# A change to a kernel

A Trainium2 kernel in Tile for eight cores. Each change is traced through the code before it is run; then its result is given, and at the end why.

## The reference

~~~python
import jax, jax.numpy as jnp
from jax import lax
import numpy as np
D_MODEL = 2048
BATCH = 1
SEQ = 512
DEPTH = 1
CHUNK = 64
QUERY_BLOCK = 128
D_MIX = D_MODEL
SB_WIDTH = D_MIX // 2
SB_HEADS = 8
SB_HEAD_DIM = SB_WIDTH // SB_HEADS
GLA_VALUE_WIDTH = D_MIX - SB_WIDTH
GLA_HEADS = 4
GLA_KEY_WIDTH = GLA_VALUE_WIDTH // 2
GLA_HEAD_K = GLA_KEY_WIDTH // GLA_HEADS
GLA_HEAD_V = GLA_VALUE_WIDTH // GLA_HEADS
GLA_GATE_RANK = 16
GLA_GATE_TAU = 16.0
NORM_EPS = 1e-6
SPLIT_SIZES = (SB_WIDTH, SB_WIDTH, SB_WIDTH, SB_WIDTH,
               GLA_KEY_WIDTH, GLA_KEY_WIDTH, GLA_VALUE_WIDTH,
               GLA_VALUE_WIDTH, GLA_GATE_RANK)
IN_WIDTH = sum(SPLIT_SIZES)
kernel_name = "hybrid_stickbreaking_gla_block"
def rms_norm(x, gain):
    xf = x.astype(jnp.float32)
    y = xf * lax.rsqrt(jnp.mean(xf * xf, axis=-1, keepdims=True) + NORM_EPS)
    return (y * gain.astype(jnp.float32)).astype(x.dtype)
def to_heads(t, n_heads):
    b, s, w = t.shape
    return t.reshape(b, s, n_heads, w // n_heads).transpose(0, 2, 1, 3)
def from_heads(t):
    b, h, s, d = t.shape
    return t.transpose(0, 2, 1, 3).reshape(b, s, h * d)
def stick_breaking_attention(q, k, v):
    _, _, s_len, d = q.shape
    scale = d ** -0.5
    outs = []
    for i in range(s_len // QUERY_BLOCK):
        start = i * QUERY_BLOCK
        end = start + QUERY_BLOCK
        qb = q[:, :, start:end].astype(jnp.float32)
        kb = k[:, :, :end].astype(jnp.float32)
        vb = v[:, :, :end].astype(jnp.float32)
        z = jnp.einsum('bhqd,bhkd->bhqk', qb, kb) * scale
        t_idx = start + jnp.arange(QUERY_BLOCK)[:, None]
        s_idx = jnp.arange(end)[None, :]
        mask = s_idx < t_idx
        log_fail = jnp.where(mask, jax.nn.log_sigmoid(-z), 0.0)
        later = lax.cumsum(log_fail, axis=3, reverse=True) - log_fail
        w = jnp.where(mask, jnp.exp(jax.nn.log_sigmoid(z) + later), 0.0)
        outs.append(jnp.einsum('bhqk,bhkd->bhqd', w, vb))
    return jnp.concatenate(outs, axis=2).astype(v.dtype)
def gated_linear_attention(q, k, v, log_alpha):
    b, h, s_len, dk = q.shape
    dv = v.shape[-1]
    n_c = s_len // CHUNK
    qf = (q.astype(jnp.float32) * dk ** -0.5).reshape(b, h, n_c, CHUNK, dk)
    kf = k.astype(jnp.float32).reshape(b, h, n_c, CHUNK, dk)
    vf = v.astype(jnp.float32).reshape(b, h, n_c, CHUNK, dv)
    cum = jnp.cumsum(log_alpha.astype(jnp.float32).reshape(b, h, n_c, CHUNK, dk), axis=3)
    q_dec = qf * jnp.exp(cum)
    k_inv = kf * jnp.exp(-cum)
    scores = jnp.einsum('bhncd,bhned->bhnce', q_dec, k_inv)
    causal = jnp.arange(CHUNK)[None, :] <= jnp.arange(CHUNK)[:, None]
    scores = jnp.where(causal, scores, 0.0)
    o_intra = jnp.einsum('bhnce,bhnev->bhncv', scores, vf)
    cum_last = cum[:, :, :, -1:, :]
    kv = jnp.einsum('bhncd,bhncv->bhndv', kf * jnp.exp(cum_last - cum), vf)
    chunk_decay = jnp.exp(cum_last[:, :, :, 0, :])
    def step(state, inp):
        dec, kv_c = inp
        return dec[..., None] * state + kv_c, state
    init = jnp.zeros((b, h, dk, dv), jnp.float32)
    _, states = lax.scan(step, init, (jnp.moveaxis(chunk_decay, 2, 0), jnp.moveaxis(kv, 2, 0)))
    states = jnp.moveaxis(states, 0, 2)
    o_inter = jnp.einsum('bhncd,bhndv->bhncv', q_dec, states)
    return (o_intra + o_inter).reshape(b, h, s_len, dv).astype(v.dtype)
def setup_float32(seed: int = 0) -> dict:
    key = jax.random.key(0)
    ks = jax.random.split(key, 11)
    f32 = jnp.float32
    x = jax.random.normal(ks[0], (BATCH, SEQ, D_MODEL), f32)
    norm_gain = 1.0 + 0.02 * jax.random.normal(ks[1], (DEPTH, D_MODEL), f32)
    w_in = jax.random.normal(ks[2], (DEPTH, D_MODEL, IN_WIDTH), f32) * D_MODEL ** -0.5
    sb_q_gain = 1.0 + 0.02 * jax.random.normal(ks[3], (DEPTH, SB_HEAD_DIM), f32)
    sb_k_gain = 1.0 + 0.02 * jax.random.normal(ks[4], (DEPTH, SB_HEAD_DIM), f32)
    sb_o_gain = 1.0 + 0.02 * jax.random.normal(ks[5], (DEPTH, SB_WIDTH), f32)
    gla_w_alpha = jax.random.normal(ks[6], (DEPTH, GLA_GATE_RANK, GLA_KEY_WIDTH), f32) * GLA_GATE_RANK ** -0.5
    gla_b_alpha = 0.1 * jax.random.normal(ks[7], (DEPTH, GLA_KEY_WIDTH), f32)
    gla_o_gain = 1.0 + 0.02 * jax.random.normal(ks[8], (DEPTH, GLA_VALUE_WIDTH), f32)
    w_out = jax.random.normal(ks[9], (DEPTH, D_MIX, D_MODEL), f32) * (0.5 * D_MIX ** -0.5)
    return {"x": x, "norm_gain": norm_gain, "w_in": w_in, "sb_q_gain": sb_q_gain,
            "sb_k_gain": sb_k_gain, "sb_o_gain": sb_o_gain, "gla_w_alpha": gla_w_alpha,
            "gla_b_alpha": gla_b_alpha, "gla_o_gain": gla_o_gain, "w_out": w_out}
def reference_float32(x, norm_gain, w_in, sb_q_gain, sb_k_gain, sb_o_gain, gla_w_alpha,
              gla_b_alpha, gla_o_gain, w_out):
    offsets = np.cumsum(SPLIT_SIZES)[:-1].tolist()
    for layer in range(DEPTH):
        h = rms_norm(x, norm_gain[layer])
        proj = jnp.einsum('bsd,de->bse', h, w_in[layer])
        (sb_q, sb_k, sb_v, sb_g, gl_q, gl_k, gl_v, gl_g, gl_lr) = jnp.split(proj, offsets, axis=-1)
        q = rms_norm(to_heads(sb_q, SB_HEADS), sb_q_gain[layer])
        k = rms_norm(to_heads(sb_k, SB_HEADS), sb_k_gain[layer])
        v = to_heads(sb_v, SB_HEADS)
        a_out = stick_breaking_attention(q, k, v)
        a_out = rms_norm(a_out, sb_o_gain[layer].reshape(SB_HEADS, 1, SB_HEAD_DIM))
        a_out = from_heads(a_out) * jax.nn.silu(sb_g)
        gate_logits = jnp.einsum('bsr,rk->bsk', gl_lr, gla_w_alpha[layer]) + gla_b_alpha[layer]
        log_alpha = jax.nn.log_sigmoid(gate_logits.astype(jnp.float32)) / GLA_GATE_TAU
        b_out = gated_linear_attention(to_heads(gl_q, GLA_HEADS), to_heads(gl_k, GLA_HEADS),
                                       to_heads(gl_v, GLA_HEADS), to_heads(log_alpha, GLA_HEADS))
        b_out = rms_norm(b_out, gla_o_gain[layer].reshape(GLA_HEADS, 1, GLA_HEAD_V))
        b_out = from_heads(b_out) * jax.nn.silu(gl_g)
        mixed = jnp.concatenate([a_out, b_out], axis=-1)
        x = x + jnp.einsum('bse,ed->bsd', mixed, w_out[layer]).astype(x.dtype)
    return x
_drawn_inputs = setup_float32
def setup_float32(seed=0):
    import zlib
    import numpy as np
    out = dict(_drawn_inputs(seed))
    spreads = {}
    factors = {'norm_gain': 5.157,
     'sb_q_gain': 8.0,
     'sb_k_gain': 8.0,
     'sb_o_gain': 8.0,
     'gla_b_alpha': 6.373,
     'gla_o_gain': 8.0}
    for name, (base, spread) in spreads.items():
        noise = np.random.default_rng([zlib.crc32(name.encode()), seed]).standard_normal(out[name].shape)
        drawn = base * np.exp(spread * noise) if base else spread * noise
        out[name] = __import__('jax').numpy.asarray(drawn.astype(out[name].dtype))
    for name, factor in factors.items():
        out[name] = (out[name] * factor).astype(out[name].dtype)
    return out
def setup_inputs():
    return {k: jnp.asarray(v).astype(jnp.bfloat16) for k, v in setup_float32(0).items()}
def reference(**inputs):
    out = reference_float32(**{k: v.astype(jnp.float32) for k, v in inputs.items()})
    return jax.tree.map(lambda v: v.astype(jnp.bfloat16), out)
~~~

## The kernel

This version passes the check below.

~~~python
from concourse import mybir, bass
from concourse.libnrt import PhysicalAddress, get_dma_mask_from_physical, logical_to_physical_core_id
BF = mybir.dt.bfloat16
FH = mybir.dt.float16
F32 = mybir.dt.float32
AF = mybir.ActivationFunctionType
OP = mybir.AluOpType
NODE = 128
CH = [(0, 0, 256), (0, 256, 512), (1, 0, 256), (1, 256, 512)]
NSEM = 10 + 2 * len(CH)
EPS = 1e-6
def input_shard_spec():
    return {"x": (None, "hbm", None), "w_out": (None, None, ("core_a", "core_b"))}
def inst(i):
    return getattr(i, "ins", i)
def phys_table(nid):
    return [logical_to_physical_core_id(l, nid, trn_type="TRN2") for l in range(NODE)]
def arms(tc, engines=(mybir.EngineType.Pool,)):
    same = phys_table(0) == phys_table(1)
    for arm in tc.SwitchCoreId(list(engines), n=NODE if same else 4 * NODE):
        tab = phys_table(arm.node_id_4 & 1)
        me = arm.pa.phys
        lg = tab.index(me)
        rank = lg % 8
        base = lg - rank
        yield rank, me, [tab[base + r] for r in range(8)]
def mask_to(me, dst, n, skip=0):
    full = get_dma_mask_from_physical(me, dst)
    es = [e for e in range(16) if full >> e & 1][skip:skip + n]
    assert len(es) == n
    return sum(1 << e for e in es)
def xfer(me, dst, n, src, dap, sem, skip=0):
    pa = PhysicalAddress.from_phys(dst)
    return bass.RemoteDMATransfer(
        dma_engine_mask=mask_to(me, dst, n, skip), srcs=[src],
        dsts=[bass.Dst(dap, rid=pa.rid, pnc=pa.pnc, write_sem=sem.sem)],
        alu_op=bass.HOSTGEN_ALU_COPY)
def kernel(tc, ins, outs):
    nc = tc.nc
    x = ins["x"][0]
    w_in = ins["w_in"][0].rearrange("(k p) c -> p k c", p=128)
    w_out = ins["w_out"][0].rearrange("(k p) c -> p k c", p=128)
    out = outs[0][0]
    pid = nc.sync.partition_id()
    hid = pid // 2
    V, A, G, T, S = nc.vector, nc.scalar, nc.gpsimd, nc.tensor, nc.sync
    PE = mybir.EngineType.PE
    with tc.tile_pool(name="cst", bufs=1) as cst, tc.tile_pool(name="big", bufs=1) as big, \
            tc.tile_pool(name="wk", bufs=8) as wk, \
            tc.tile_pool(name="ps", bufs=8, space=bass.MemoryType.PSUM) as psp:
        def ps(shape=(128, 512), dt=F32):
            return psp.tile(list(shape), dt, tag="ps", name="ps")
        def M(o, l, r, st, sp):
            T.matmul(o, l, r, start=st, stop=sp, skip_group_check=True)
        def c(j):
            return slice(128 * j, 128 * j + 128)
        allG = big.tile([128, 2, 8, 128], BF, name="allG")
        allS = big.tile([128, 2, 8, 128], BF, name="allS")
        stat2 = big.tile([2, 512], BF, name="stat2")
        gqk = big.tile([128, 2, 512], FH, name="gqk")
        sqk = big.tile([128, 2, 512], FH, name="sqk")
        xTp = big.tile([128, 2, 16, 128], FH, name="xTp")
        rsp = cst.tile([128, 2], F32, name="rsp")
        fin = big.tile([128, 4, 2048], BF, name="fin")
        grow = cst.tile([16, 128], BF, name="grow")
        A.dma_start(out=grow[:], in_=ins["norm_gain"][0].rearrange("(k p) -> k p", p=128))
        A.preload_act_table_set("natural_log_exp_and_others")
        xt = big.tile([128, 2, 2048], BF, name="xt")
        wsv = big.tile([128, 16, 128], BF, name="wsv")
        wgv = big.tile([128, 16, 144], BF, name="wgv")
        w_qk = big.tile([128, 16, 256], BF, name="w_qk")
        qkoff = hid * 256 + (pid % 2) * 1024
        S.dma_start(out=xt[:, 0, 0:1024], in_=x[0:128, 0:1024])
        S.dma_start(out=xt[:, 0, 1024:2048], in_=x[0:128, 1024:2048])
        S.dma_start(out=xt[:, 1, :], in_=x[128:256, :])
        S.dma_start(out=w_qk[:, 0:8, :], in_=w_in[:, 0:8, bass.ds(qkoff, 256)])
        S.dma_start(out=w_qk[:, 8:16, :], in_=w_in[:, 8:16, bass.ds(qkoff, 256)])
        prow = cst.tile([5, 128], BF, name="prow")
        walp = cst.tile([16, 128], BF, name="walp")
        for j, (nm, off) in enumerate([("sb_q_gain", None), ("sb_k_gain", None), ("gla_b_alpha", hid * 128),
                                       ("sb_o_gain", pid * 128), ("gla_o_gain", pid * 128)]):
            src = ins[nm][0]
            src = src if off is None else src[bass.ds(off, 128)]
            S.dma_start(out=prow[j:1 + j, :], in_=src.rearrange("(o p) -> o p", o=1))
        S.dma_start(out=walp[:], in_=ins["gla_w_alpha"][0][:, bass.ds(hid * 128, 128)])
        wo = big.tile([128, 16, 512], BF, name="wo")
        xres = big.tile([128, 2, 512], BF, name="xres")
        negm = cst.tile([128, 4, 128], BF, name="negm")
        V.memset(negm[:], 0.0)
        idb = cst.tile([128, 128], BF, name="idb")
        G.memset(idb[:], 1.0)
        G.affine_select(out=idb[:], in_=idb[:], pattern=[[-1, 128]], compare_op=OP.is_equal, fill=0.0,
                        base=0, channel_multiplier=1)
        zw = cst.tile([128, 512], BF, name="zw")
        V.memset(zw[:], 0.0)
        onesb = cst.tile([128, 128], BF, name="onesb")
        V.memset(onesb[:], 1.0)
        onesh = cst.tile([128, 128], FH, name="onesh")
        V.memset(onesh[:], 1.0)
        onesm = cst.tile([128, 128], BF, name="onesm")
        V.memset(onesm[:], 1.0 / 128)
        onec = cst.tile([128, 1], BF, name="onec")
        V.memset(onec[:], 1.0 / 256)
        negone = cst.tile([128, 128], BF, name="negone")
        V.memset(negone[:], -1.0)
        gmask = cst.tile([128, 128], F32, name="gmask")
        V.memset(gmask[:], 1.0)
        cmask = cst.tile([128, 512], F32, name="cmask")
        epsc = cst.tile([128, 1], F32, name="epsc")
        V.memset(epsc[:], EPS)
        with tc.collective(replica_groups=[list(range(8))],
                           shared_outs=[allG[:], allS[:], stat2[:], fin[:], gqk[:], sqk[:], xTp[:], rsp[:]], sems=NSEM) as cc, \
                tc.manual_schedule(engines={PE, mybir.EngineType.DVE}):
            s_stat, s_qk, s_sqk, s_r = cc.sems[0:4]
            s_x, s_G, s_S = cc.sems[4:6], cc.sems[6:8], cc.sems[8:10]
            s_F = [cc.sems[10:10 + len(CH)], cc.sems[10 + len(CH):10 + 2 * len(CH)]]
            vodd = V.partition_id() % 2
            pw = ps()
            for _ in range(5):
                M(pw[:], zw[:, 0:128], zw[:], True, True)
            pp = ps((128, 16), BF)
            T.transpose(pp[:], grow[:], idb[0:16, 0:16])
            gainT = cst.tile([128, 16], BF, name="gainT")
            V.tensor_copy(gainT[:], pp[:])
            xTo = big.tile([128, 2, 16, 128], FH, name="xTo")
            xT = big.tile([128, 4, 16, 128], FH, name="xT")
            rso = cst.tile([128, 2], F32, name="rso")
            rstd = cst.tile([128, 4], F32, name="rstd")
            ssq = cst.tile([128, 2], F32, name="ssq")
            RB = big.tile([128, 512], F32, name="RB")
            sv = [big.tile([128, 128], BF, name=f"sv{i}") for i in range(4)]
            gv = [big.tile([128, 144], BF, name=f"gv{i}") for i in range(4)]
            lrT = big.tile([16, 512], BF, name="lrT")
            def xpose(i):
                for hf in range(2):
                    p = ps((128, 8, 128), BF)
                    for k in range(8):
                        kk = hf * 8 + k
                        T.transpose(p[:, k, :], xt[:, i, kk * 128:kk * 128 + 128], idb[:])
                    ev = V.tensor_tensor(xTo[:, i, hf * 8:hf * 8 + 8, :], p[:],
                                         gainT[:, hf * 8:hf * 8 + 8].unsqueeze(2).to_broadcast([128, 8, 128]), OP.mult)
                A.activation(wo[:, 0:4, :].rearrange("p a b -> p (a b)"), xt[:, i, :], AF.Square, accum_out=ssq[:, i:i + 1])
                return ev
            def vproj(i, w, dst, n):
                pv = ps()
                for k in range(16):
                    M(pv[:, 0:n], xT[:, i, k, :], w[:, k, :], k == 0, k == 15)
                A.activation(dst[i][:], pv[:, 0:n], AF.Copy, scale=rstd[:, i:i + 1])
            def proj(p, w, ks=range(16)):
                for k in ks:
                    M(p[:], w[:, k, :], xT[:, :, k, :], k == 0, k == 15)
            pqk = [ps(), ps()]
            def qkproj(i, ks):
                src = xTo if i < 2 else xTp
                for h in range(2):
                    for k in ks:
                        M(pqk[h][:, c(i)], w_qk[:, k, c(h)], src[:, i % 2, k, :], k == 0, k == 15)
            k0, k1 = range(0, 8), range(8, 16)
            xpose(0)
            gate_ev = xpose(1)
            A.activation(rso[:], ssq[:], AF.Ln, bias=epsc[:], scale=1.0 / 2048)
            A.activation(rso[:], rso[:], AF.Exp, scale=-0.5)
            for rank, me, ph in arms(tc):
                for i in range(2):
                    for hf in range(2):
                        hs = slice(hf * 8, hf * 8 + 8)
                        cc.remote_dma_fused([xfer(me, ph[rank ^ 1], 16, xTo[:, i, hs, :], xTp[:, i, hs, :], s_x[i])])
                cc.remote_dma_fused([xfer(me, ph[rank ^ 1], 1, rso[:], rsp[:], s_r)])
            cc.wait_inc(s_x[0], 32, acquire=[xTp[:, 0]])
            cc.wait_inc(s_x[1], 32, acquire=[xTp[:, 1]])
            cc.wait_inc(s_r, 1, acquire=[rsp[:]])
            nu = cst.tile([128, 128], BF, name="nu")
            G.affine_select(out=nu[:], in_=negone[:], pattern=[[-1, 128]], compare_op=OP.is_gt, fill=0.0,
                            base=0, channel_multiplier=1)
            G.affine_select(out=negm[:], in_=negm[:], pattern=[[0, 4], [1, 128]], compare_op=OP.is_gt, fill=-1e20,
                            base=0, channel_multiplier=-1)
            G.affine_select(out=gmask[:], in_=gmask[:], pattern=[[1, 128]], compare_op=OP.is_ge, fill=0.0,
                            base=0, channel_multiplier=-1)
            G.memset(gmask[0:64, 64:128], 0.0)
            G.memset(cmask[:], 1.0)
            G.memset(cmask[:].rearrange("p (n c) -> p n c", c=64)[:, :, 0:1], 0.0)
            def late_dma(t, src, after):
                wi = S.dma_start(out=t, in_=src)
                tc.add_manual_dep(inst(wi), inst(after).name,
                                  mybir.DependencyInfo(mybir.DependencyClass.Sync, mybir.DependencyReason.DATA),
                                  reason="loads follow the pair exchange")
            def load_w(name, off, after):
                t = big.tile([128, 16, 128], BF, name=name)
                late_dma(t[:], w_in[:, :, bass.ds(off, 128)], after)
                return t
            late_dma(wgv[:, :, 0:128], w_in[:, :, bass.ds(pid * 128 + 5120, 128)], gate_ev)
            late_dma(wgv[:, :, 128:144], w_in[:, :, 7168:7184], gate_ev)
            w_glx = load_w("w_glx", hid * 128 + (pid % 2) * 512 + 4096, gate_ev)
            late_dma(wsv[:], w_in[:, :, bass.ds(pid * 128 + 2048, 128)], gate_ev)
            w_sbg = load_w("w_sbg", pid * 128 + 3072, gate_ev)
            qkproj(0, k0)
            qkproj(0, k1)
            qkproj(1, k0)
            qkproj(1, k1)
            qkproj(2, range(16))
            qkproj(3, range(16))
            V.tensor_copy(xT[:, bass.ds(vodd * 2, 2), :, :], xTo[:])
            def norm1(p):
                sq = wk.tile([128, 512], BF, tag="sq", name="sq", bufs=3)
                A.activation(sq[:], p[:], AF.Square)
                return sq
            pb = ps()
            for i in range(4):
                dg = wk.tile([128, 128], FH, tag="dg", name="dg", bufs=4)
                V.tensor_scalar(dg[:], idb[:], (rso, rsp)[i // 2][:, i % 2:i % 2 + 1], None, OP.mult)
                M(pb[:, c(i)], onesh[:], dg[:], True, True)
            V.tensor_copy(xT[:, bass.ds(2 - vodd * 2, 2), :, :], xTp[:])
            V.tensor_copy(rstd[:, bass.ds(vodd * 2, 2)], rso[:])
            V.tensor_copy(rstd[:, bass.ds(2 - vodd * 2, 2)], rsp[:])
            RBl = wk.tile([128, 512], F32, tag="t", name="RBl")
            V.tensor_copy(RBl[:], pb[:])
            raw = [wk.tile([128, 512], F32, tag="t", name="raw") for _ in range(2)]
            sq = [None] * 2
            for h in range(2):
                V.tensor_tensor(raw[h][:], pqk[h][:], RBl[:], OP.mult)
                sq[h] = norm1(raw[h])
            V.tensor_copy(RB[:, bass.ds(vodd * 256, 256)], RBl[:, 0:256])
            V.tensor_copy(RB[:, bass.ds(256 - vodd * 256, 256)], RBl[:, 256:512])
            vproj(0, wgv, gv, 144)
            vproj(1, wgv, gv, 144)
            qx = big.tile([128, 2, 512], FH, name="qx")
            for h in range(2):
                pm = ps()
                M(pm[:], onesm[:], sq[h][:], True, True)
                f = wk.tile([128, 512], F32, tag="t", name="f")
                A.activation(f[:], pm[:], AF.Ln, bias=epsc[:])
                A.activation(f[:], f[:], AF.Exp, scale=-0.5)
                qxi = V.tensor_tensor(qx[:, h, :], raw[h][:], f[:], OP.mult)
            w_glg = load_w("w_glg", pid * 128 + 6144, qxi)
            ppb = ps((128, 5), BF)
            T.transpose(ppb[:], prow[:], idb[0:5, 0:5])
            prmf = cst.tile([128, 5], F32, name="prmf")
            V.tensor_copy(prmf[:], ppb[:])
            qg, kg, balp, sbog, glog = (prmf[:, j:j + 1] for j in range(5))
            qgs = cst.tile([128, 1], F32, name="qgs")
            V.tensor_scalar(qgs[:], qg, kg, 128.0 ** -0.5, OP.mult, OP.mult)
            for rank, me, ph in arms(tc):
                o = rank % 2
                cc.remote_dma_fused([xfer(me, ph[rank - o + h], 4, qx[:, h, 256 * j:256 * j + 256],
                                          sqk[:, o, 256 * (o ^ j):256 * (o ^ j) + 256], s_sqk, skip=8 * h + 4 * j)
                                     for h in range(2) for j in range(2)])
            cc.wait_inc(s_sqk, 16, acquire=[sqk[:]])
            for i in (2, 3):
                vproj(i, wgv, gv, 144)
            px = ps()
            proj(px, w_glx, range(0, 4))
            pl = ps((16, 512), BF)
            for i in range(4):
                T.transpose(pl[:, c(i)], gv[i][:, 128:144], idb[:])
            V.tensor_copy(lrT[:], pl[:])
            proj(px, w_glx, range(4, 8))
            pL = ps()
            M(pL[:], walp[:], lrT[:], True, True)
            proj(px, w_glx, range(8, 16))
            na = wk.tile([128, 512], F32, tag="t", name="na")
            A.activation(na[:], pL[:], AF.Abs, bias=balp)
            A.activation(na[:], na[:], AF.Exp, scale=-1.0)
            A.activation(na[:], na[:], AF.Ln, bias=1.0)
            la = wk.tile([128, 512], F32, tag="t", name="la")
            V.tensor_scalar(la[:], pL[:], balp, 0.0, OP.add, OP.min)
            gx = big.tile([128, 512], FH, name="gx")
            qn = sqk[:, 0, :]
            kn = big.tile([128, 512], FH, name="kn")
            V.tensor_scalar(kn[:], sqk[:, 1, :], qgs[:], None, OP.mult)
            gxi = V.tensor_tensor(gx[:], px[:], RB[:], OP.mult)
            for r0, r1 in ((0, 8), (8, 16)):
                late_dma(wo[:, r0:r1, :], w_out[:, r0:r1, :], gxi)
            late_dma(xres[:], x[:, bass.ds((pid // 2) * 512, 512)].rearrange("(t p) c -> p t c", p=128), gxi)
            for rank, me, ph in arms(tc):
                o = rank % 2
                cc.remote_dma_fused([xfer(me, ph[d], 8, gx[:], gqk[:, o, :], s_qk, skip=8 * j)
                                     for j, d in enumerate([rank, rank ^ 1])])
            cc.wait_inc(s_qk, 16, acquire=[gqk[:]])
            V.tensor_tensor(la[:], la[:], na[:], OP.subtract)
            cum = wk.tile([128, 512], F32, tag="t", name="cum")
            V.tensor_tensor_scan(cum[:], cmask[:], la[:], 0.0, OP.mult, OP.add)
            Ep = big.tile([128, 512], F32, name="Ep")
            Em = big.tile([128, 512], F32, name="Em")
            A.activation(Em[:], cum[:], AF.Exp, scale=-1.0 / 16)
            A.activation(Ep[:], cum[:], AF.Exp, scale=1.0 / 16)
            dec = Ep[:].rearrange("p (n c) -> p n c", c=64)[:, :, 63:64]
            zD, zE, zF = ps(), ps(), ps()
            M(zD[:], idb[:], negm[:].rearrange("p a b -> p (a b)"), True, False)
            for j in range(4):
                M(zD[:, c(j)], kn[:, c(j)], qn[:, c(j)], False, True)
            M(zE[:, 0:384], kn[:, c(0)], qn[:, 128:512], True, True)
            M(zE[:, 384:512], kn[:, c(2)], qn[:, 384:512], True, True)
            M(zF[:, 0:256], kn[:, c(1)], qn[:, 256:512], True, True)
            ki = big.tile([128, 512], BF, name="ki")
            V.tensor_tensor(ki[:], gqk[:, 1, :], Em[:], OP.mult)
            kd = big.tile([128, 512], BF, name="kd")
            V.tensor_tensor(kd[:].rearrange("p (n c) -> p n c", c=64), ki[:].rearrange("p (n c) -> p n c", c=64),
                            dec.to_broadcast([128, 8, 64]), OP.mult)
            qd = big.tile([128, 512], BF, name="qd")
            V.scalar_tensor_tensor(qd[:], gqk[:, 0, :], 128.0 ** -0.5, Ep[:], OP.mult, OP.mult)
            nl, ls = [], []
            for z, n in ((zD, 512), (zE, 512), (zF, 256)):
                a = wk.tile([128, 512], F32, tag="t", name="a")
                A.activation(a[:, 0:n], z[:, 0:n], AF.Abs)
                A.activation(a[:, 0:n], a[:, 0:n], AF.Exp, scale=-1.0)
                A.activation(a[:, 0:n], a[:, 0:n], AF.Ln, bias=1.0)
                t1 = big.tile([128, 512], BF, name=f"nl{len(nl)}")
                t2 = big.tile([128, 512], BF, name=f"ls{len(nl)}")
                V.scalar_tensor_tensor(t1[:, 0:n], z[:, 0:n], 0.0, a[:, 0:n], OP.max, OP.add)
                V.scalar_tensor_tensor(t2[:, 0:n], z[:, 0:n], 0.0, a[:, 0:n], OP.min, OP.subtract)
                nl.append(t1)
                ls.append(t2)
            for i in range(4):
                vproj(i, wsv, sv, 128)
            def gate1(p):
                g = wk.tile([128, 512], F32, tag="t", name="g")
                V.tensor_tensor(g[:], p[:], RB[:], OP.mult)
                V.tensor_scalar(g[:], g[:], -40.0, None, OP.max)
                return g
            def gate2(g, nm):
                e = wk.tile([128, 512], F32, tag="t", name="e")
                A.activation(e[:], g[:], AF.Exp, scale=-1.0)
                A.activation(e[:], e[:], AF.Ln, bias=1.0)
                A.activation(e[:], e[:], AF.Exp, scale=-1.0)
                sg = big.tile([128, 512], F32, name=nm)
                V.tensor_tensor(sg[:], g[:], e[:], OP.mult)
                return sg
            pg = ps()
            proj(pg, w_sbg, range(0, 8))
            pT = ps((128, 4, 128), BF)
            for j in range(4):
                T.transpose(pT[:, j, :], kd[:, c(j)], idb[:])
            kdT = big.tile([128, 4, 128], BF, name="kdT")
            A.activation(kdT[:], pT[:], AF.Copy)
            psc = ps()
            for j in range(4):
                M(psc[:, c(j)], ki[:, c(j)], qd[:, c(j)], True, True)
            sT = big.tile([128, 4, 128], BF, name="sT")
            V.tensor_tensor(sT[:], psc[:].rearrange("p (a b) -> p a b", a=4),
                            gmask[:].unsqueeze(1).to_broadcast([128, 4, 128]), OP.mult)
            proj(pg, w_sbg, range(8, 16))
            gS = gate1(pg)
            pkv = [ps(), ps()]
            for n in range(7):
                b = n % 2
                M(pkv[b][:, c(n // 2)], kdT[64 * b:64 * b + 64, n // 2, :], gv[n // 2][64 * b:64 * b + 64, 0:128],
                  True, True)
            St = [None] + [big.tile([128, 128], BF, name=f"St{n}") for n in range(1, 8)]
            A.activation(St[1][:], pkv[0][:, 0:128], AF.Copy)
            for n in range(1, 7):
                V.scalar_tensor_tensor(St[n + 1][:], St[n][:], dec[:, n, :], pkv[n % 2][:, c(n // 2)], OP.mult, OP.add)
            D, E, F = nl
            PD, PE_, PF = ps(), ps(), ps()
            M(PD[:], nu[:], D[:], True, False)
            M(PD[:], idb[:], ls[0][:], False, True)
            M(PE_[:], nu[:], E[:], True, False)
            M(PE_[:, 0:128], negone[:], D[:, c(1)], False, False)
            M(PE_[:, 128:384], negone[:], F[:, 0:256], False, False)
            M(PE_[:, 128:256], negone[:], D[:, c(2)], False, False)
            M(PE_[:, 256:384], negone[:], E[:, 384:512], False, False)
            M(PE_[:, 256:384], negone[:], D[:, c(3)], False, False)
            M(PE_[:, 384:512], negone[:], D[:, c(3)], False, False)
            M(PE_[:], idb[:], ls[1][:], False, True)
            M(PF[:, 0:256], nu[:], F[:, 0:256], True, False)
            M(PF[:, 0:128], negone[:], D[:, c(2)], False, False)
            M(PF[:, 128:256], negone[:], E[:, 384:512], False, False)
            M(PF[:, 128:256], negone[:], D[:, c(3)], False, False)
            M(PF[:, 0:256], idb[:], ls[2][:, 0:256], False, True)
            w = []
            for P_, n in ((PD, 512), (PE_, 512), (PF, 256)):
                t = big.tile([128, 512], BF, name=f"w{len(w)}")
                A.activation(t[:, 0:n], P_[:, 0:n], AF.Exp)
                w.append(t)
            wD, wE, wF = w
            sgS = gate2(gS, "sgS")
            ph_ = [ps(), ps()]
            def glg(h, ks):
                for k in ks:
                    M(ph_[h][:, 0:256], w_glg[:, k, :], xT[:, h:4:2, k, :], k == 0, k == 15)
            glg(0, range(0, 4))
            po = ps()
            M(po[:, c(0)], sv[0][:], wD[:, c(0)], True, True)
            M(po[:, 128:512], sv[0][:], wE[:, 0:384], True, False)
            M(po[:, c(1)], sv[1][:], wD[:, c(1)], False, True)
            M(po[:, 256:512], sv[1][:], wF[:, 0:256], False, False)
            M(po[:, c(2)], sv[2][:], wD[:, c(2)], False, True)
            M(po[:, c(3)], sv[2][:], wE[:, 384:512], False, False)
            M(po[:, c(3)], sv[3][:], wD[:, c(3)], False, True)
            sqo = norm1(po)
            pO = ps()
            for j in range(4):
                M(pO[:, c(j)], gv[j][:, 0:128], sT[:, j, :], True, False)
                for n in (2 * j, 2 * j + 1):
                    if n:
                        M(pO[:, 64 * n:64 * n + 64], St[n][:], qd[:, 64 * n:64 * n + 64], False, True)
            gsq = norm1(pO)
            glg(0, range(4, 7))
            pm = ps()
            M(pm[:], onesm[:], sqo[:], True, True)
            glg(0, range(7, 10))
            pst = ps((1, 512))
            M(pst[:], onec[:], gsq[:], True, True)
            glg(0, range(10, 16))
            gm = wk.tile([128, 512], F32, tag="t", name="gm")
            V.scalar_tensor_tensor(gm[:], po[:], sbog, sgS[:], OP.mult, OP.mult)
            strow = big.tile([1, 512], BF, name="strow")
            V.tensor_copy(strow[:], pst[:])
            for rank, me, ph in arms(tc):
                o = rank % 2
                cc.remote_dma_fused([xfer(me, ph[d], 1, strow[:], stat2[o:o + 1, :], s_stat, skip=j)
                                     for j, d in enumerate([rank, rank ^ 1])])
            cc.wait_inc(s_stat, 2, acquire=[stat2[:]])
            f = wk.tile([128, 512], F32, tag="t", name="f")
            A.activation(f[:], pm[:], AF.Ln, bias=epsc[:])
            A.activation(f[:], f[:], AF.Exp, scale=-0.5)
            def tl(t, h):
                return t[:].rearrange("p (b a f) -> p a b f", a=2, f=128)[:, h]
            mixS = big.tile([128, 2, 4, 2, 128], BF, name="mixS")
            def dup(t, h):
                V.tensor_copy(t[:, h, 1], t[:, h, 0])
                V.tensor_copy(t[:, h, 2:4], t[:, h, 0:2])
            def send(dst, src, h, sem):
                return cc.remote_dma_broadcast_einops(dst[:, h], src[:, h].rearrange("p d b f -> p (d b f)"),
                                                      remote_sem=sem[h], rearrange="R p (S f) -> S p R f")
            V.tensor_tensor(mixS[:, 0, 0], tl(gm, 0), tl(f, 0), OP.mult)
            A.activation(mixS[:, 0, 1:4], mixS[:, 0, 0].unsqueeze(1).to_broadcast([128, 3, 2, 128]), AF.Copy)
            cc.wait_inc(s_S[0], send(allS, mixS, 0, s_S), acquire=[allS[:, 0]])
            fS = f
            gh = wk.tile([128, 512], F32, tag="t", name="g")
            eh = wk.tile([128, 512], F32, tag="t", name="e")
            def gevac(h):
                V.tensor_tensor(tl(gh, h), ph_[h][:, 0:256].rearrange("p (b f) -> p b f", f=128), tl(RB, h), OP.mult)
                V.tensor_scalar(tl(gh, h), tl(gh, h), -40.0, None, OP.max)
            og = wk.tile([128, 512], F32, tag="t", name="og")
            mixG = big.tile([128, 2, 4, 2, 128], BF, name="mixG")
            def gprod(h):
                V.scalar_tensor_tensor(tl(og, h), tl(pO, h), glog, tl(gh, h), OP.mult, OP.mult)
            def gln(h):
                A.activation(tl(eh, h), tl(gh, h), AF.Exp, scale=-1.0)
                A.activation(tl(eh, h), tl(eh, h), AF.Ln, bias=1.0)
            def gexp(h):
                V.scalar_tensor_tensor(tl(eh, h), tl(f, h), 0.5, tl(eh, h), OP.mult, OP.add)
                A.activation(tl(eh, h), tl(eh, h), AF.Exp, scale=-1.0)
            gevac(0)
            gln(0)
            V.tensor_tensor(mixS[:, 1, 0], tl(gm, 1), tl(fS, 1), OP.mult)
            dup(mixS, 1)
            incS = send(allS, mixS, 1, s_S)
            gprod(0)
            glg(1, range(0, 8))
            pms = ps()
            M(pms[:], onesb[0:2, :], stat2[:], True, True)
            glg(1, range(8, 16))
            f = wk.tile([128, 512], F32, tag="t", name="f")
            A.activation(tl(f, 0), tl(pms, 0), AF.Ln, bias=epsc[:])
            gexp(0)
            gevac(1)
            V.tensor_tensor(mixG[:, 0, 0], tl(og, 0), tl(eh, 0), OP.mult)
            dup(mixG, 0)
            cc.wait_inc(s_S[1], incS, acquire=[allS[:, 1]])
            cc.wait_inc(s_G[0], send(allG, mixG, 0, s_G), acquire=[allG[:, 0]])
            A.activation(tl(f, 1), tl(pms, 1), AF.Ln, bias=epsc[:])
            gln(1)
            gprod(1)
            gexp(1)
            V.tensor_tensor(mixG[:, 1, 0], tl(og, 1), tl(eh, 1), OP.mult)
            dup(mixG, 1)
            cc.wait_inc(s_G[1], send(allG, mixG, 1, s_G), acquire=[allG[:, 1]])
            pout = [ps() for _ in CH]
            def oS(q):
                h, a, b = CH[q]
                for r in range(8):
                    M(pout[q][:, 0:b - a], allS[:, h, r, :], wo[:, r, a:b], r == 0, False)
            def oG(q):
                h, a, b = CH[q]
                for r in range(8):
                    M(pout[q][:, 0:b - a], allG[:, h, r, :], wo[:, 8 + r, a:b], False, r == 7)
                V.tensor_tensor(fin[:, h, a:b], pout[q][:, 0:b - a], xres[:, h, a:b], OP.add)
            oS(0)
            oS(1)
            oS(2)
            oG(0)
            oG(1)
            oG(2)
            oS(3)
            oG(3)
            f4 = fin[:].rearrange("p t (j c) -> p t j c", j=4)
            o4 = out.rearrange("(t p) (j c) -> p t j c", p=128, j=4)
            for rank, me, ph in arms(tc, (mybir.EngineType.Pool, mybir.EngineType.SP, mybir.EngineType.Activation)):
                for q, (h, a, b) in enumerate(CH):
                    if rank:
                        t, j = 2 * (rank % 2) + h, rank // 2
                        cc.remote_dma_fused([xfer(me, ph[0], 8, fin[:, h, a:b], f4[:, t, j, a:b], s_F[rank % 2][q])])
                    else:
                        cc.wait_inc(s_F[0][q], 24, acquire=[f4[:, h, 1:4, a:b]])
                        cc.wait_inc(s_F[1][q], 32, acquire=[f4[:, 2 + h, :, a:b]])
                        S.dma_start(out=o4[:, h, :, a:b], in_=f4[:, h, :, a:b])
                        A.dma_start(out=o4[:, 2 + h, :, a:b], in_=f4[:, 2 + h, :, a:b])
~~~

## The check

Each version is built for the chip and then run in the instruction-level simulator with its race detector on. The run must end, and the outputs must be finite and agree with the reference within bounds. A version can fail by a data race, a semaphore race, a deadlock, NaN or inf, wrong values, a read of memory that it has not written, or a refusal by the build. The simulator fills memory that was never written with NaN and refuses most reads of bytes that still belong to an earlier tile. Tile gives a tile its slot at its first write; tiles of one tag take their slots in the order in which the code first writes them, while other ready work may be reordered; a deadlock over slots is found when the kernel is built.

## Change 1, to the kernel above

~~~diff
--- before.py
+++ after.py
@@ -1,3 +1,4 @@
+from contextlib import ExitStack
 from concourse import mybir, bass
 from concourse.libnrt import PhysicalAddress, get_dma_mask_from_physical, logical_to_physical_core_id
 BF = mybir.dt.bfloat16
@@ -72,9 +73,10 @@
         qkoff = hid * 256 + (pid % 2) * 1024
         S.dma_start(out=xt[:, 0, 0:1024], in_=x[0:128, 0:1024])
         S.dma_start(out=xt[:, 0, 1024:2048], in_=x[0:128, 1024:2048])
-        S.dma_start(out=xt[:, 1, :], in_=x[128:256, :])
-        S.dma_start(out=w_qk[:, 0:8, :], in_=w_in[:, 0:8, bass.ds(qkoff, 256)])
-        S.dma_start(out=w_qk[:, 8:16, :], in_=w_in[:, 8:16, bass.ds(qkoff, 256)])
+        S.dma_start(out=xt[:, 1, 0:1024], in_=x[128:256, 0:1024])
+        S.dma_start(out=xt[:, 1, 1024:2048], in_=x[128:256, 1024:2048])
+        for k in range(0, 16, 4):
+            S.dma_start(out=w_qk[:, k:k + 4, :], in_=w_in[:, k:k + 4, bass.ds(qkoff, 256)])
         prow = cst.tile([5, 128], BF, name="prow")
         walp = cst.tile([16, 128], BF, name="walp")
         for j, (nm, off) in enumerate([("sb_q_gain", None), ("sb_k_gain", None), ("gla_b_alpha", hid * 128),
@@ -85,14 +87,14 @@
         S.dma_start(out=walp[:], in_=ins["gla_w_alpha"][0][:, bass.ds(hid * 128, 128)])
         wo = big.tile([128, 16, 512], BF, name="wo")
         xres = big.tile([128, 2, 512], BF, name="xres")
+        zw = cst.tile([128, 512], BF, name="zw")
+        V.memset(zw[:], 0.0)
         negm = cst.tile([128, 4, 128], BF, name="negm")
         V.memset(negm[:], 0.0)
         idb = cst.tile([128, 128], BF, name="idb")
         G.memset(idb[:], 1.0)
         G.affine_select(out=idb[:], in_=idb[:], pattern=[[-1, 128]], compare_op=OP.is_equal, fill=0.0,
                         base=0, channel_multiplier=1)
-        zw = cst.tile([128, 512], BF, name="zw")
-        V.memset(zw[:], 0.0)
         onesb = cst.tile([128, 128], BF, name="onesb")
         V.memset(onesb[:], 1.0)
         onesh = cst.tile([128, 128], FH, name="onesh")
@@ -110,7 +112,8 @@
         V.memset(epsc[:], EPS)
         with tc.collective(replica_groups=[list(range(8))],
                            shared_outs=[allG[:], allS[:], stat2[:], fin[:], gqk[:], sqk[:], xTp[:], rsp[:]], sems=NSEM) as cc, \
-                tc.manual_schedule(engines={PE, mybir.EngineType.DVE}):
+                ExitStack() as order:
+            order.enter_context(tc.manual_schedule(engines={PE, mybir.EngineType.DVE, mybir.EngineType.Activation}))
             s_stat, s_qk, s_sqk, s_r = cc.sems[0:4]
             s_x, s_G, s_S = cc.sems[4:6], cc.sems[6:8], cc.sems[8:10]
             s_F = [cc.sems[10:10 + len(CH)], cc.sems[10 + len(CH):10 + 2 * len(CH)]]
@@ -120,7 +123,7 @@
                 M(pw[:], zw[:, 0:128], zw[:], True, True)
             pp = ps((128, 16), BF)
             T.transpose(pp[:], grow[:], idb[0:16, 0:16])
-            gainT = cst.tile([128, 16], BF, name="gainT")
+            gainT = cst.tile([128, 16], F32, name="gainT")
             V.tensor_copy(gainT[:], pp[:])
             xTo = big.tile([128, 2, 16, 128], FH, name="xTo")
             xT = big.tile([128, 4, 16, 128], FH, name="xT")
@@ -131,15 +134,19 @@
             sv = [big.tile([128, 128], BF, name=f"sv{i}") for i in range(4)]
             gv = [big.tile([128, 144], BF, name=f"gv{i}") for i in range(4)]
             lrT = big.tile([16, 512], BF, name="lrT")
-            def xpose(i):
-                for hf in range(2):
-                    p = ps((128, 8, 128), BF)
-                    for k in range(8):
-                        kk = hf * 8 + k
+            def xpose(i, on_act):
+                for g in range(4):
+                    p = ps((128, 4, 128), BF)
+                    for k in range(4):
+                        kk = g * 4 + k
                         T.transpose(p[:, k, :], xt[:, i, kk * 128:kk * 128 + 128], idb[:])
-                    ev = V.tensor_tensor(xTo[:, i, hf * 8:hf * 8 + 8, :], p[:],
-                                         gainT[:, hf * 8:hf * 8 + 8].unsqueeze(2).to_broadcast([128, 8, 128]), OP.mult)
-                A.activation(wo[:, 0:4, :].rearrange("p a b -> p (a b)"), xt[:, i, :], AF.Square, accum_out=ssq[:, i:i + 1])
+                    if g in on_act:
+                        for k in range(4):
+                            kk = g * 4 + k
+                            ev = A.activation(xTo[:, i, kk, :], p[:, k, :], AF.Copy, scale=gainT[:, kk:kk + 1])
+                    else:
+                        ev = V.tensor_tensor(xTo[:, i, g * 4:g * 4 + 4, :], p[:],
+                                             gainT[:, g * 4:g * 4 + 4].unsqueeze(2).to_broadcast([128, 4, 128]), OP.mult)
                 return ev
             def vproj(i, w, dst, n):
                 pv = ps()
@@ -154,12 +161,15 @@
                 src = xTo if i < 2 else xTp
                 for h in range(2):
                     for k in ks:
-                        M(pqk[h][:, c(i)], w_qk[:, k, c(h)], src[:, i % 2, k, :], k == 0, k == 15)
-            k0, k1 = range(0, 8), range(8, 16)
-            xpose(0)
-            gate_ev = xpose(1)
+                        M(pqk[h][:, c(i)], w_qk[:, k, c(h)], src[:, i % 2, k, :], i == 0 and k == 0, k == 15)
+            xpose(0, (1,))
+            gate_ev = xpose(1, (1, 3))
+            for i in range(2):
+                A.activation(wo[:, 0:4, :].rearrange("p a b -> p (a b)"), xt[:, i, :], AF.Square, accum_out=ssq[:, i:i + 1])
             A.activation(rso[:], ssq[:], AF.Ln, bias=epsc[:], scale=1.0 / 2048)
             A.activation(rso[:], rso[:], AF.Exp, scale=-0.5)
+            order.close()
+            order.enter_context(tc.manual_schedule(engines={PE, mybir.EngineType.DVE}))
             for rank, me, ph in arms(tc):
                 for i in range(2):
                     for hf in range(2):
@@ -193,10 +203,9 @@
             w_glx = load_w("w_glx", hid * 128 + (pid % 2) * 512 + 4096, gate_ev)
             late_dma(wsv[:], w_in[:, :, bass.ds(pid * 128 + 2048, 128)], gate_ev)
             w_sbg = load_w("w_sbg", pid * 128 + 3072, gate_ev)
-            qkproj(0, k0)
-            qkproj(0, k1)
-            qkproj(1, k0)
-            qkproj(1, k1)
+            for k in range(0, 16, 4):
+                for i in range(2):
+                    qkproj(i, range(k, k + 4))
             qkproj(2, range(16))
             qkproj(3, range(16))
             V.tensor_copy(xT[:, bass.ds(vodd * 2, 2), :, :], xTo[:])
@@ -465,7 +474,7 @@
             gexp(1)
             V.tensor_tensor(mixG[:, 1, 0], tl(og, 1), tl(eh, 1), OP.mult)
             dup(mixG, 1)
-            cc.wait_inc(s_G[1], send(allG, mixG, 1, s_G), acquire=[allG[:, 1]])
+            incG = send(allG, mixG, 1, s_G)
             pout = [ps() for _ in CH]
             def oS(q):
                 h, a, b = CH[q]
@@ -476,22 +485,29 @@
                 for r in range(8):
                     M(pout[q][:, 0:b - a], allG[:, h, r, :], wo[:, 8 + r, a:b], False, r == 7)
                 V.tensor_tensor(fin[:, h, a:b], pout[q][:, 0:b - a], xres[:, h, a:b], OP.add)
+            f4 = fin[:].rearrange("p t (j c) -> p t j c", j=4)
+            def out_send(q, rank, me, ph):
+                h, a, b = CH[q]
+                cc.remote_dma_fused([xfer(me, ph[0], 8, fin[:, h, a:b], f4[:, 2 * (rank % 2) + h, rank // 2, a:b],
+                                          s_F[rank % 2][q])])
             oS(0)
             oS(1)
             oS(2)
             oG(0)
+            for rank, me, ph in arms(tc):
+                if rank:
+                    out_send(0, rank, me, ph)
+            cc.wait_inc(s_G[1], incG, acquire=[allG[:, 1]])
             oG(1)
             oG(2)
             oS(3)
             oG(3)
-            f4 = fin[:].rearrange("p t (j c) -> p t j c", j=4)
             o4 = out.rearrange("(t p) (j c) -> p t j c", p=128, j=4)
             for rank, me, ph in arms(tc, (mybir.EngineType.Pool, mybir.EngineType.SP, mybir.EngineType.Activation)):
                 for q, (h, a, b) in enumerate(CH):
-                    if rank:
-                        t, j = 2 * (rank % 2) + h, rank // 2
-                        cc.remote_dma_fused([xfer(me, ph[0], 8, fin[:, h, a:b], f4[:, t, j, a:b], s_F[rank % 2][q])])
-                    else:
+                    if rank and q:
+                        out_send(q, rank, me, ph)
+                    elif rank == 0:
                         cc.wait_inc(s_F[0][q], 24, acquire=[f4[:, h, 1:4, a:b]])
                         cc.wait_inc(s_F[1][q], 32, acquire=[f4[:, 2 + h, :, a:b]])
                         S.dma_start(out=o4[:, h, :, a:b], in_=f4[:, h, :, a:b])
~~~

### Trace

1. Hunks in order.
 - `ExitStack` import.
 - `xt[:, 1]` load split into two column halves; `w_qk` load split into four row groups.
 - `zw` allocation and memset moved above `negm`.
 - `manual_schedule` now entered through `order`, with Activation added at first.
 - `gainT` becomes F32.
 - `xpose` uses four PSUM tiles of (128,4,128) BF under tag `ps`; some are evacuated by ScalarE.
 - `qkproj` start flag becomes `i == 0 and k == 0`; the Squares move after both `xpose` calls; `order.close()` and re-entry follow.
 - `qkproj` calls for i=0 and i=1 are interleaved by groups of four k.
 - The last G send stores `incG`; its wait moves after `oG(0)`.
 - `f4` and `out_send` are defined earlier; chunk 0 is sent in its own `arms` block; the final block skips q=0 for nonzero ranks.

2. Loads. `xt[:, 1, 0:1024]` and `xt[:, 1, 1024:2048]` together cover the old row. For `w_qk`, k = 0, 4, 8, 12 gives rows 0:4, 4:8, 8:12, 12:16, all 16, with the same `qkoff` columns. `zw` is still memset before `M(pw[:], zw[:, 0:128], zw[:], True, True)`. Every byte read is written first, under its own name.

3. `gainT` in F32. Its writer is `V.tensor_copy(gainT[:], pp[:])`, a BF read of PSUM and an F32 write of SBUF. The vector multiply then takes one PSUM input (`p`, BF) and one SBUF input (F32) and writes FH to SBUF. One PSUM input is within the one-input limit that the Trainium skill's "PSUM — Partial Sum Buffer" gives for VectorE. The values are the same BF gains widened exactly.

4. ScalarE evacuation: `A.activation(xTo[:, i, kk, :], p[:, k, :], AF.Copy, scale=gainT[:, kk:kk + 1])`. A [128,1] F32 pointer scale is an allowed operand, ScalarE may read 2-byte PSUM data, and the output is in SBUF, so the 4-byte PSUM write rule does not arise.
 Indices for i=0: g=0 kk 0..3 on DVE, g=1 kk 4..7 on ACT, g=2 kk 8..11 on DVE, g=3 kk 12..15 on DVE. For i=1: g=0 and g=2 on DVE, g=1 and g=3 on ACT. All 16 slabs are written once, each scaled by gain kk, matching `kk * 128` in the transpose.
 Do the two engines share a bank? Each g has its own `ps` tile padded to a bank, so ACT on g=1 and DVE on g=2 touch different banks; PE to reader order on one tile is a dependency that Tile generates.

5. PSUM slots. `tag="ps"` has 8 slots. First writes run: `pw` (1), `pp` (2), i=0 g0..g3 (3..6), i=1 g0, g1 (7, 8), i=1 g2 (9), g3 (10), `pqk[0]` (11), `pqk[1]` (12). `pqk` is created before the transposes but gets its slot at its first matmul, later.
 Tile 9 needs a free slot, such as that of `pw`: it has only its five matmuls, earlier on PE. Tile 10 needs another, such as that of `pp`: its reader is the `gainT` copy, first on DVE in the block. Tiles 11 and 12 need two more free slots, such as those of i=0 g0 (DVE) and g1 (ACT).
 Can the new ACT order hold a slot for ever? In the fixed ACT order, the first entries are the four activations of i=0 g1, then eight for i=1, then two Squares, `Ln`, `Exp`. None needs a result later than the transposes. DVE order is `gainT`, g0, g2, g3, then i=1 g0, g2; none of them waits for the Squares. No cycle appears.

6. Squares. Both write the same scratch `wo[:, 0:4, :]` and different columns of `ssq`, and both read `xt`, which is loaded by S. The first real load of `wo` is a `late_dma` after `gxi`; the write-after-write on `wo` is a tracked tile dependency. `rso` is computed from both columns after them.

7. `order.close()` pops the first schedule; `order.enter_context` on the same stack is legal Python, and the stack exits inside `cc`, as the old context did. The name `order` is not reused below. What `manual_schedule` does when entered twice is not printed. The visible effect is that ACT is free again from the pair exchange on.

8. `gate_ev` is now the ACT instruction for i=1 kk=15, not a DVE one. `late_dma` takes `inst(after).name` and a Sync dependency. Its targets are `wgv`, `w_glx`, `wsv` and `w_sbg`, none of which is read or written by xpose, so correctness does not hang on this edge. The exchange itself reads `xTo`, whose writers on both engines are tracked.

9. Start flags. Suspicion: with i=0 and i=1 open together in one bank, does one start wipe the other's partial sums? Order per bank h: i=0 k=0 start=True, k=1..3; then i=1 k=0..3 with start False; i=0 k=4..7; i=1 k=4..7; and so on to k=15. Only one start occurs per bank. `pqk[h]` is (128,512) F32, exactly 2 KiB. The PSUM page states that a `first_mm` matmul clears the bits of the whole bank across the quadrants it writes, here all four.
 So c(1), c(2) and c(3) have clear bits. The first i=1 matmul overwrites c(1) and sets the bits; k=1 adds. Middle trip, i=0 k=8: bits of c(0) are set and no start has intervened, so it adds. Then `qkproj(2, range(16))` at k=0 overwrites c(2), and i=3 overwrites c(3).
 Is i=0 k=0 truly first in the bank? PE is under manual order, and the first loop trip is k=0, i=0, with h=0 before h=1 in separate banks. This is the page's idiom of disjoint columns with one start. The stale transpose data from the earlier tile is overwritten, not added.

10. Reads of `w_qk[:, k]` run k 0..3 against DMA group 0, and so on. `xTp` is read at i=2 and 3 after `wait_inc(s_x[0], 32)` and `wait_inc(s_x[1], 32)`; these counts are unchanged at two sends of 16 engines.

11. Moved G wait. Reads before it: `oS(0)` and `oS(1)` use `allS[:, 0]`; `oS(2)` uses `allS[:, 1]`, acquired by `cc.wait_inc(s_S[1], incS, ...)`; `oG(0)` has h=0 and reads `allG[:, 0]`, acquired from `s_G[0]`. `oG(1)` also has h=0. `oG(2)` and `oG(3)` have h=1 and come after `cc.wait_inc(s_G[1], incG, acquire=[allG[:, 1]])`. No early read.
 Could the cores deadlock? Each core issues its second G send before the chunk-0 block, and chunk 0 needs `s_G[0]` and `s_S[0]`, and also `s_S[1]` because `oS(2)` stands before `oG(0)` in the PE order; their sends come earlier. No peer needs core 0 to consume chunk 0 first.

12. Chunk-0 send. The source `fin[:, 0, 0:256]` is written by the add in `oG(0)`, before the block; the later add for q=1 writes 256:512, disjoint. The destination on core 0 is `f4[:, 2*(rank%2), rank//2, 0:256]`: rank 1 gives (2,0), rank 2 (0,1), rank 7 (2,3). Core 0's own chunk is (0,0), which no other rank writes.
 Counts for q=0: even ranks 2, 4, 6 at 8 each give 24; odd ranks 1, 3, 5, 7 give 32, as awaited. In the last block `if rank and q` sends q=1..3, so no double increment occurs; `elif rank == 0` runs the two waits and two output DMAs for each of the four q. For rank 1 q=0 neither branch runs.
 `pa`, masks and skip=0 are the same as before. Rank 0's arm in the new block has no instruction; its handling is not printed, and nothing shown forbids it.

13. Weighing. No fault was followed to an end. The riskiest new access is the interleaved accumulation in `pqk`, and the line `i == 0 and k == 0` closes it, since one start clears the whole bank for four disjoint column blocks. The remaining doubt is in builder behaviour out of sight: re-entered schedules and the empty arm. The forecast is a pass.

Verdict before the run: it passes the check (chance of passing: 87 in 100).

### Result

The version passed the check.

## Why change 1 passed

A near version gave wrong values:

~~~text
AssertionError: relative error 3.631417e-01 > 2e-2
assert 0.36314170405274276 < 0.02
~~~

From that version to this one:

~~~diff
--- before.py
+++ after.py
@@ -162,5 +162,5 @@
                 for h in range(2):
                     for k in ks:
-                        M(pqk[h][:, c(i)], w_qk[:, k, c(h)], src[:, i % 2, k, :], k == 0, k == 15)
+                        M(pqk[h][:, c(i)], w_qk[:, k, c(h)], src[:, i % 2, k, :], i == 0 and k == 0, k == 15)
             xpose(0, (1,))
             gate_ev = xpose(1, (1, 3))
~~~

The place most likely to break is the new loop `for k in range(0, 16, 4): for i in range(2): qkproj(i, range(k, k + 4))`. It keeps two accumulation groups, `c(0)` and `c(1)`, open in one bank, since `pqk[h]` is (128, 512) F32, exactly 2 KiB.

The rule comes from the PSUM skill page: a start matmul clears the written-bits of the whole bank in the quadrants it writes, and a later matmul without start overwrites where the bit is clear.

With `i == 0 and k == 0`, each bank gets one start, its first matmul. The first matmuls of i=1, 2 and 3 find clear bits and overwrite; every later k adds.

The near version differs only in `k == 0`. There i=0 accumulates k=0..3, then i=1 at k=0 starts and clears the bits of `c(0)`. At k=4, i=0 overwrites, so `c(0)` keeps k=4..15 and loses four of its 16 terms, in both heads of `pqk`. The starts for i=2 and i=3 come after `c(0)` and `c(1)` are complete and clear only bits. Finite, wrong projections fit the message, relative error 3.631417e-01; it names no tile.

The kernel before the change also used `k == 0`, but there `qkproj(0, k0)` and `qkproj(0, k1)` finished `c(0)` before `qkproj(1, k0)` began.

The trace in hindsight. The forecast was right. Step 9 decided it: it asked whether one group's start wipes the other's sums, ran the order by hand and closed it with the single start per bank, which is what the near run isolates. Recounts agree: ten `ps` tiles before `pqk`, twelve ScalarE evacuations, 24 and 32 on `s_F`, 32 on each `s_x`. Steps 7 and 12 left open the re-entered `manual_schedule` and rank 0's empty arm; the pass shows that both build and run in the simulator, and a chip run is not run.

To carry over. When a change interleaves accumulation groups that share a PSUM bank and quadrants, recount the starts in issue order: on trn2 a start inside another open group makes that group's next matmul overwrite its sum, with no error but the values.
